# A change to a kernel

A Trainium2 kernel in raw Bass. Each change is traced through the code before it is run; then its result is given, and at the end why.

## The inputs

From the reference program:

~~~python
D_MODEL = 1024
BATCH = 1
SEQ = 256
DEPTH = 2
N_MIXERS = 3
CHUNK = 128
Q_BLOCK = 128
NORM_EPS = 1e-6
MEM_TOKENS = 256
MEM_HEADS = 4
MEM_HEAD_DIM = 128
MEM_WIDTH = MEM_HEADS * MEM_HEAD_DIM
GM_GROUPS = 8
GM_GROUP_DIM = 128
GM_WIDTH = GM_GROUPS * GM_GROUP_DIM
MLA_HEADS = 8
MLA_NOPE = 128
MLA_ROPE = 64
MLA_V = 128
MLA_Q_LORA = 768
MLA_KV_LORA = 256
ROPE_THETA = 10000.0
ML_HEADS = 4
ML_DV = 256
ML_DK = 128
CONV_K = 4
FF_DENSE = 2816
N_EXPERTS = 8
TOP_K = 2
FF_EXPERT = 1792
kernel_name = 'hybrid_gmlp_mla_mlstm_memory_moe_trunk'
~~~

The reference program's inputs, by name, type and shape:

~~~text
x: float32 [1, 256, 1024]
mem: float32 [1, 256, 1024]
positions: int32 [1, 256]
attn_norm: float32 [2, 1024]
mem_norm: float32 [2, 1024]
w_mem_kv: float32 [2, 1024, 1024]
ffn_norm: float32 [2, 1024]
final_norm: float32 [1024]
gm_w_in: float32 [1, 1024, 2560]
gm_v_norm: float32 [1, 1024]
gm_w_s: float32 [1, 8, 128, 128]
gm_b_s: float32 [1, 8, 128]
gm_w_out: float32 [1, 1536, 1024]
mla_w_in: float32 [1, 1024, 1600]
mla_q_norm: float32 [1, 768]
mla_w_uq: float32 [1, 768, 1536]
mla_kv_norm: float32 [1, 256]
mla_w_ukv: float32 [1, 256, 2048]
mla_w_out: float32 [1, 1536, 1024]
ml_w_in: float32 [0, 1024, 3592]
ml_conv_w: float32 [0, 4, 1024]
ml_conv_b: float32 [0, 1024]
ml_gate_b: float32 [0, 8]
ml_h_norm: float32 [0, 1024]
ml_w_out: float32 [0, 1536, 1024]
ff_w_gate: float32 [1, 1024, 2816]
ff_w_up: float32 [1, 1024, 2816]
ff_w_down: float32 [1, 2816, 1024]
moe_w_router: float32 [1, 1024, 8]
moe_b_router: float32 [1, 8]
moe_w_gate: float32 [1, 8, 1024, 1792]
moe_w_up: float32 [1, 8, 1024, 1792]
moe_w_down: float32 [1, 8, 1792, 1024]
~~~

## The kernel

This version passes the check below. Parts that the changes do not touch are left out, as marked.

~~~python
import numpy as np
import concourse.bass as bass
from concourse import mybir
from contextlib import ExitStack
F32 = mybir.dt.float32
F32R = mybir.dt.float32r
I32 = mybir.dt.int32
ALU = mybir.AluOpType
ACT = mybir.ActivationFunctionType
AX = mybir.AxisListType
P = 128
D = 1024
SEQ = 256
NT = SEQ // P
KD = D // P
# ... lines 16 to 27 left out
E = 8
# ... lines 29 to 35 left out
NEG = -1e30
# ... lines 37 to 39 left out
BLOCKS = 2 * E + 2
# ... lines 41 to 44 left out
UNIT = 3584
RAW, SPLIT = 3, 2
# ... lines 47 to 51 left out
        part = float(np.floor(m * 512) / 512 * 2.0 ** int(e))
# ... lines 53 to 55 left out
def build(nc, x, mem, positions, attn_norm, mem_norm, w_mem_kv, ffn_norm, final_norm,
# ... lines 57 to 92 left out
    for h0, n_heads, c0, c1 in ((0, HEADS, NOPE, QK), (0, 4, 0, NOPE), (4, 4, 0, NOPE)):
        units.append((by_head[:, :, h0:h0 + n_heads, c0:c1], QL // P, n_heads * (c1 - c0)))
    U_UQ = [U_QR + 1, U_QR + 2]
    U_UKV = [add(mla_w_ukv[0], 0, KVL // P, c * 1024, 1024) for c in range(2)]
    U_O1 = add_out(mla_w_out[0])
    U_OUT = (U_O0, U_O1)
    U_MOE = len(units)
# ... lines 100 to 104 left out
    def bounds(u):
        k, n = shape_of(u)
        if u < U_FINE:
            return (0, k * n // 2, k * n)
        if u >= U_MOE:
            return tuple(UNIT * i // FINE for i in range(FINE + 1))
        first = [UNIT // 2 * i // (FINE // 2) for i in range(FINE // 2)]
        rest = k * n - UNIT // 2
        return (*first, *(UNIT // 2 + rest * i // (FINE // 2) for i in range(FINE // 2 + 1)))
    def n_pieces(u, it=0):
# ... lines 115 to 117 left out
        for name, count in jobs:
# ... lines 119 to 121 left out
    A_OF = numbered(("q0", 2), ("gv0", 1), ("k0", 2), ("v0", 1), ("gv1", 1), ("gu", 2), ("mix", 2),
# ... lines 123 to 127 left out
    A_V = [A_OF["v0"], A_OF["v1"]]
    A_GV, A_GU = (A_OF["gv0"], A_OF["gv1"]), A_OF["gu"]
    A_MIX = A_OF["mix"]
    A_OUT = [A_OF["out0"], A_OF["out1"]]
    A_FF = [A_OF["ff0"], A_OF["ff1"]]
    A_C = A_OF["c"]
    A_UQ = A_OF["uq"]
    A_UKV = A_OF["ukv"]
    A_RT = A_OF["router"]
    A_MOE = A_OF["experts"]
    T_OF = numbered(("x0", 4), ("mem0", 4), ("ws", 2), ("att0", 8), ("u", 4), ("fn0", 4),
# ... lines 139 to 143 left out
    T_FN = [T_OF["fn0"], T_OF["fn1"]]
    T_FH = [T_OF["fh0"], T_OF["fh1"]]
    T_C, T_ROPE = T_OF["c"], T_OF["rope"]
    T_MOE = T_OF["experts"]
    S_MEM = [0, 4]
    S_LAT = 8
    S_MOE = 14
    slots = nc.dram_tensor("slots", (BLOCKS, P, D), F32, kind="Internal").ap()
    slot_rows = slots.rearrange("b p d -> (b p) d")
    XN_OF = numbered(("x0", 4), ("mem0", 2), ("fn0", 4), ("mem1", 2), ("x1", 4), ("fn1", 4), ("final", NT))
    N_MEM, N_X, N_FN, N_CQ, N_CKV, N_FINAL = (0, 3), (1, 4), (2, 7), 5, 6, 8
# ... lines 155 to 164 left out
        def t_out(self, g):
            return self.t0 + 2 * g + 2 if g < self.n - 1 else self.last_out
    ctx = ExitStack()
    with ctx:
        def sb(name, shape, dt=F32):
            return ctx.enter_context(nc.sbuf_tensor(name, shape, dt))
        def sem(name):
            return ctx.enter_context(nc.semaphore(name))
        raw = sb("raw", [P, RAW * UNIT])
        hi = sb("hi", [P, SPLIT * UNIT], F32R)
        lo = sb("lo", [P, SPLIT * UNIT], F32R)
        xT = [sb(f"xT_{s}", [P, CAT * SEQ], F32R) for s in ("hi", "lo")]
        wk = [sb(f"wk_{s}", [P, 3072], F32R) for s in ("hi", "lo")]
        sel = sb("sel", [P, NT * P], F32R)
# ... lines 179 to 183 left out
        GB1 = sb("GB1", [P, D])
# ... lines 185 to 189 left out
        ones = sb("ones", [P, P])
        tri = sb("tri", [P, P])
        tris = sb("tris", [P, P])
# ... lines 193 to 198 left out
        ssum = sb("ssum", [P, 9, 2])
        rstd = sb("rstd", [P, 9, 2])
# ... lines 201 to 203 left out
        gbs = sb("gbs", [P, NG])
        mx = sb("mx", [P, 14, 4])
        nb = sb("nb", [P, 14, 4])
        den = sb("den", [P, 14, 4])
# ... lines 208 to 214 stand in the diff
        nround = sb("nround", [P, 1], I32)
        slot_of = sb("slot_of", [P, NT, E])
        slot_last = sb("slot_last", [P, NT])
        gate_last = sb("gate_last", [P, NT])
        gate_row = sb("gate_row", [P, 2, NT])
        rowf = sb("rowf", [P, 2, 2, NT])
        row_kept = sb("row_kept", [P, 2, NT], I32)
        row_to = sb("row_to", [P, 2, NT], I32)
        row_from = sb("row_from", [P, 2, NT], I32)
        A = [[ctx.enter_context(nc.psum_tensor(f"A{p}{t}", [P, 512], F32)) for t in range(2)]
             for p in range(2)]
        T = [ctx.enter_context(nc.psum_tensor(f"T{b}", [P, 512], F32)) for b in range(2)]
        S = [ctx.enter_context(nc.psum_tensor(f"S{b}", [P, 512], F32)) for b in range(2)]
# ... lines 228 to 232 left out
        used = sem("used")
        t_done, s_done = sem("t_done"), sem("s_done")
        mixed_done, route_mm, scat_done = sem("mixed_done"), sem("route_mm"), sem("scat_done")
        a_free = [sem(f"a_free{i}") for i in range(2)]
        t_free = [sem(f"t_free{i}") for i in range(2)]
# ... lines 238 to 241 left out
        gb1_in, gb2_in = sem("gb1_in"), sem("gb2_in")
        gbs_in, rope_in, rout_in, mem2_in = sem("gbs_in"), sem("rope_in"), sem("rout_in"), sem("mem2_in")
        consts, ones_set, gain_spread = sem("consts"), sem("ones_set"), sem("gain_spread")
        ssum_done = sem("ssum_done")
        rstd_done = sem("rstd_done")
        pool_step = sem("pool_step")
        xn_done = sem("xn_done")
# ... lines 249 to 252 left out
        rope_ang, rope_cs, rope_done = sem("rope_ang"), sem("rope_cs"), sem("rope_done")
        kr_copied = sem("kr_copied")
        c_ready = sem("c_ready")
# ... lines 256 to 263 stand in the diff
        xs_hi, xs_done = sem("xs_hi"), sem("xs_done")
        act_step = sem("act_step")
        dve_step = sem("dve_step")
        out_done = sem("out_done")
        block = ctx.enter_context(nc.Block())
        xTv = [a[:, :].rearrange("p (k s) -> p k s", s=SEQ) for a in xT]
# ... lines 270 to 272 left out
        xs = [a[:, 0:NT * D].rearrange("p (t d) -> p t d", t=NT) for a in wk]
        ys = [a[:, NT * D:NT * D + D] for a in wk]
        xrow, yrow = R1[:, 0:D], R1[:, D:2 * D]
        xn = R1[:, :].rearrange("p (t d) -> p t d", t=NT)
# ... lines 277 to 281 left out
        xnT = R2[:, :].rearrange("p (k s) -> p k s", k=KD)
# ... lines 283 to 295 left out
        iota = R3[:, 3072:3072 + P]
        sel_end = kr[:, 0].rearrange("p t s -> p (t s)")
        rows_n = R2[:, :].rearrange("p (t d) -> p t d", t=NT)
# ... lines 299 to 302 left out
        junk, junk_v, junk_end = R3[:, 3072:4096], R3[:, 2048:3072], R1[:, D:2 * D]
# ... lines 304 to 309 left out
        def part(ring, u, kk, c0, n):
            at = (u % SPLIT) * UNIT + kk * shape_of(u)[1] + c0
            return ring[:, at:at + n]
# ... lines 313 to 388 left out
        def _(pe):
            def a_job(j):
                if j >= 2:
                    pe.wait_ge(a_free[j % 2], 2 * (j // 2))
                return A[j % 2]
# ... lines 394 to 401 left out
            def split_ready(u, kk, it=0):
                n = shape_of(u)[1]
                columns_ready(u, kk * n, (kk + 1) * n, it)
# ... lines 405 to 410 left out
            def three(out, stat, mov, start, stop):
                nc.tensor.matmul(out, stat[0], mov[1], start=start, stop=False)
                nc.tensor.matmul(out, stat[1], mov[0], start=False, stop=False)
                return nc.tensor.matmul(out, stat[0], mov[0], start=False, stop=stop)
# ... lines 415 to 443 left out
            def transposes(j, blocks):
                bank = t_job(j)
                for i, b in enumerate(blocks):
                    last = nc.tensor.transpose(bank[:, i * P:(i + 1) * P], b, ident[:, :])
                last.then_inc(t_done, 1)
            def transposed(*jobs):
                for j in jobs:
                    pe.wait_ge(t_free[j % 2], 2 * (j // 2 + 1))
            def half_T(src, name, j0, half, parts=2):
                for t in range(NT):
                    pe.wait_ge(xn_done, XN_OF[name] + (2 * half + t + 1 if parts == 2 else t + 1))
                    transposes(j0 + 2 * half + t, [src[:, t, (4 * half + i) * P:(4 * half + i + 1) * P]
                                                   for i in range(4)])
            def attend(a, g, scores):
                if g + 1 < a.n:
                    t, hs, n = a.groups[g + 1]
                    bank = s_job(a.s0 + g + 1)
                    for i, hd in enumerate(hs):
                        last = scores(bank[:, i * n:(i + 1) * n], hd, t, n)
                    last.then_inc(s_done, 1)
                if 0 <= g < a.n:
                    pe.wait_ge(prob_done, a.s0 + g + 1)
                    transposes(a.t_prob(g), [PP[:, g % 2, i * P:(i + 1) * P] for i in range(4)])
                if g >= 1:
                    t, hs, n = a.groups[g - 1]
                    transposed(a.t_prob(g - 1))
                    bank = t_job(a.t_out(g - 1))
                    nk = n // P
                    for i, hd in enumerate(hs):
                        for b in range(nk):
                            at = (i * nk + b) * P
                            last = nc.tensor.matmul(bank[:, i * P:(i + 1) * P],
                                                    a.values[:, b, hd * P:(hd + 1) * P],
                                                    PPT[:, (g - 1) % 2, at:at + P],
                                                    start=b == 0, stop=b == nk - 1)
                    last.then_inc(t_done, 1)
# ... lines 480 to 482 left out
            def lat_scores(out, hd, t, n):
                nc.tensor.matmul(out, qn[:, hd, t * P:(t + 1) * P], kn[:, hd, 0:n],
                                 start=True, stop=False)
                return nc.tensor.matmul(out, qrT[:, hd // 2, t * P:(t + 1) * P],
# ... lines 487 to 495 stand in the diff
                        pair[c] = a_job(A_OUT[layer] + c)
                    project(U_OUT[layer][r][c], pair[c], xTv, OUT_ROWS[r], r == 0, r == 2,
                            inside.get(i))
            def nothing():
# ... lines 500 to 665 left out
            def rows_8():
                attend(att, 0, lat_scores)
                transposed(mem_heads[1].t_out(2), mem_heads[1].t_out(3))
            def rows_0():
                attend(att, 3, lat_scores)
# ... lines 671 to 716 stand in the diff
                for b in range(2):
                    j = tj + b
                    pe.wait_ge(t_free[j % 2], ve * PER_T + 2 * (j // 2))
                    for i in range(4):
# ... lines 721 to 727 stand in the diff
            bank = s_job(S_MOE)
            for t in range(NT):
                last = nc.tensor.transpose(bank[:, t * P:(t + 1) * P], sel_end[:, t * P:(t + 1) * P], ident[:, :])
# ... lines 731 to 807 left out
            scatter(0)
            scatter(1)
        @block.scalar
# ... lines 811 to 817 stand in the diff
                if u in (U_QR, *U_UQ):
# ... lines 819 to 825 stand in the diff
                    act_copy(piece(hi, SPLIT, u, i), piece(raw, RAW, u, i)).then_inc(hi_done, 1)
            def square_sums(n, src, n_cols=D, c0=0, scratch=junk):
                for t in range(NT):
                    if n or t:
                        act.wait_ge(ssum_done, 2 * n + t)
                    nc.scalar.activation(scratch[:, 0:n_cols], src[:, t, c0:c0 + n_cols], ACT.Square,
                                         accum_out=ssum[:, n, t:t + 1]).then_inc(ssum_done, 1)
            def t_bank(j, n=4):
                act.wait_ge(t_done, j + 1)
                return T[j % 2][:, 0:n * P].rearrange("p (k s) -> p k s", k=n)
# ... lines 836 to 871 left out
            def scaled(n, t):
                return rstd[:, n, t:t + 1]
# ... lines 874 to 924 left out
            def residual_in(j0):
                for j in (j0, j0 + 1):
                    act.wait_ge(a_free[j % 2], 2 * (j // 2 + 1))
# ... lines 928 to 1028 left out
            for t in range(NT):
                act_copy(qrT[:, :, t * P:(t + 1) * P], t_bank(T_ROPE + t)
                         ).then_inc(t_free[(T_ROPE + t) % 2], 2)
            j = T_ROPE + 2
            act.wait_ge(t_done, j + 1)
            act_copy(krT[:, :, :].rearrange("p b s -> p (b s)"), T[j % 2][:, :]).then_inc(t_free[j % 2], 2)
            attend(att, 4, mem_scale(1))
            att = lat_heads
            attend(att, -1, lat_scale)
            split(U_UKV[0] + 2)
            keys_values(1)
# ... lines 1040 to 1069 stand in the diff
                    act.wait_ge(t_done, it * PER_T + j + 1)
                    act_copy(xg[0][:, b * 512:(b + 1) * 512], T[j % 2][:, :]).then_inc(t_free[j % 2], 1)
            def output_rows(c, ve):
                act.wait_ge(used, ve * MU + U_MOE)
# ... lines 1074 to 1080 left out
            def silu(c, ve):
# ... lines 1082 to 1085 left out
                for b in range(2):
                    nc.scalar.activation(esilu[:, b * EN:(b + 1) * EN], A[j % 2][b][:, 0:EN], ACT.Silu
                                         ).then_inc(a_free[j % 2], 1)
            def hidden_hi(c, tj, ve):
                for n, blocks in enumerate((4, 3)):
                    j, at = tj + n, (7 * c + 4 * n) * P
                    act.wait_ge(t_done, ve * PER_T + j + 1)
# ... lines 1093 to 1098 stand in the diff
            act.wait_ge(route_done, 1)
            rounds = act.value_load(nround[0:1, 0:1], min_val=E, max_val=2 * E)
            U, t1 = U_MOE, T_MOE + 2
            with act.Fori(0, rounds) as ve:
# ... lines 1103 to 1124 left out
            for t in range(NT):
# ... lines 1126 to 1128 left out
                if t:
                    act.wait_ge(ssum_done, 2 * N_FINAL + 1)
                nc.scalar.activation(junk_end, h[:, t, :], ACT.Square,
                                     accum_out=ssum[:, N_FINAL, t:t + 1]).then_inc(ssum_done, 1)
        @block.vector
        def _(dve):
            steps = [0]
            def step(ins):
# ... lines 1137 to 1144 stand in the diff
                                            ).then_inc(lo_done, 1)
            def normalise(n, src, dst, gain):
                dve.wait_ge(rstd_done, n + 1)
                for t in range(NT):
                    nc.vector.scalar_tensor_tensor(dst[:, t, :], src[:, t, :], rstd[:, n, t:t + 1],
                                                   gain[:, :], ALU.mult, ALU.mult).then_inc(xn_done, 1)
            def times_gain(half, gain):
                cols = slice(half * 512, (half + 1) * 512)
                times_row(half, gain[:, cols])
            def times_row(half, row):
                cols = slice(half * 512, (half + 1) * 512)
# ... lines 1156 to 1209 left out
            def add_residual(j, c0, n, u):
                dve.wait_ge(used, u + 1)
                for t in range(NT):
                    nc.vector.tensor_tensor(h[:, t, c0:c0 + n], A[j % 2][t][:, 0:n], h[:, t, c0:c0 + n],
                                            ALU.add).then_inc(a_free[j % 2], 1)
            def added(j):
                dve.wait_ge(a_free[j % 2], 2 * (j // 2 + 1))
# ... lines 1217 to 1458 left out
            split(U_UKV[1] + 2)
            (a0, a1), (b0, b1), (c0, c1) = U_OUT[1]
            for stages, u in (((1,), a0), ((2, 3), a1), ((4,), b0), ((5, 6), b1)):
# ... lines 1462 to 1518 stand in the diff
                                            ALU.subtract).then_inc(t_free[j % 2], 1)
            def output_lo(c):
                dve.wait_ge(y_hi, c + 1)
                cols = slice(c * 512, (c + 1) * 512)
                nc.vector.tensor_tensor(ys[1][:, cols], S[(S_MOE + c) % 2][:, :], ys[0][:, cols].bitcast(F32),
                                        ALU.subtract).then_inc(s_free[(S_MOE + c) % 2], 1)
# ... lines 1525 to 1527 left out
            def add_outputs(t):
                for c in range(2):
                    s = S_MOE + 2 + 2 * t + c
                    dve.wait_ge(scat_done, 2 * t + c + 1)
                    cols = slice(c * 512, (c + 1) * 512)
                    nc.vector.scalar_tensor_tensor(h[:, t, cols], S[s % 2][:, :], gate_last[:, t:t + 1],
                                                   h[:, t, cols], ALU.mult, ALU.add).then_inc(s_free[s % 2], 1)
            def multiply(c, ve, t_before):
# ... lines 1536 to 1539 left out
                for b in range(2):
                    cols = slice(b * EN, (b + 1) * EN)
                    nc.vector.tensor_tensor(ehid[:, cols], A[ju % 2][b][:, 0:EN], esilu[:, cols],
                                            ALU.mult).then_inc(a_free[ju % 2], 1)
            def hidden_lo(c, tj, ve):
                for n, blocks in enumerate((4, 3)):
                    j, at = tj + n, (7 * c + 4 * n) * P
                    dve.wait_ge(t_free[j % 2], ve * PER_T + 2 * (j // 2) + 1)
# ... lines 1548 to 1583 stand in the diff
                split(U + 2, ve)
                split(U + 3, ve)
                split(U + 4, ve)
# ... lines 1587 to 1616 left out
        def _(pool):
            steps = [0]
            def step(ins):
                steps[0] += 1
                ins.then_inc(pool_step, 1)
                pool.wait_ge(pool_step, steps[0])
            def gain(dst, vector, done, n=D):
                pool.dma_start(dst, vector.partition_broadcast(P)).then_inc(done, 16)
            def inverse_rms(out, sums, n_values, done, cols):
                step(nc.gpsimd.tensor_scalar(out, sums, 1.0 / n_values, EPS, ALU.mult, ALU.add))
                nc.gpsimd.tensor_tensor(out, out, mhalf[:, 0:cols], ALU.pow).then_inc(done, 1)
            def norm(n, n_values=D):
                pool.wait_ge(ssum_done, 2 * n + 2)
                inverse_rms(rstd[:, n, :], ssum[:, n, :], n_values, rstd_done, NT)
# ... lines 1631 to 1634 left out
            step(nc.gpsimd.affine_select(out=ident[:, :], in_=ident[:, :], pattern=[[-1, P]],
                                         compare_op=ALU.not_equal, fill=1.0, base=0, channel_multiplier=1))
            step(nc.gpsimd.affine_select(out=tri[:, :], in_=tri[:, :], pattern=[[1, P]],
                                         compare_op=ALU.is_ge, fill=0.0, base=0, channel_multiplier=-1))
            step(nc.gpsimd.affine_select(out=tris[:, :], in_=tris[:, :], pattern=[[1, P]],
# ... lines 1640 to 1646 stand in the diff
            nc.gpsimd.memset(sel[:, :].bitcast(F32), 0.0).then_inc(zero_set, 1)
            pool.wait_ge(xn_done, XN_OF["mem0"])
            gain(GB2[:, :], ffn_norm[0], gb2_in)
            pool.dma_start(gbs[:, :], gm_b_s[0].rearrange("g t -> t g"),
                           allow_slow_non_contiguous=True).then_inc(gbs_in, 16)
            pool.dma_start(posi[:, :], positions.rearrange("a (t p) -> p (a t)", p=P),
                           allow_slow_non_contiguous=True).then_inc(rope_in, 16)
# ... lines 1654 to 1659 stand in the diff
            inverse_rms(vrs[:, :, :].rearrange("p t g -> p (t g)"), vss[:, :, :].rearrange("p t g -> p (t g)"),
                        P, vrs_done, NT * NG)
            pool.wait_ge(vn_done, NT)
            gain(GB1[:, :], mem_norm[1], gb1_in)
            norm(N_FN[0])
            pool.wait_ge(xn_done, XN_OF["mem1"])
            gain(GB2[:, :], attn_norm[1], gb2_in)
            j = A_FF[1] + 7
            pool.wait_ge(a_free[j % 2], 2 * (j // 2 + 1))
# ... lines 1669 to 1671 left out
            pool.wait_ge(xn_done, XN_OF["x1"])
            gain(GB1[:, 0:QL], mla_q_norm[0], gb1_in)
            gain(GB1[:, QL:D], mla_kv_norm[0], gb1_in)
            norm(N_CQ, QL)
# ... lines 1676 to 1686 stand in the diff
            pool.wait_ge(row_to_set, 1)
            for k in range(2):
# ... lines 1689 to 1695 stand in the diff
            pool.wait_ge(y_stored, rounds * 16 + 16)
            step(nc.gpsimd.tensor_tensor(row_from[:, :, :], row_to[:, :, :], row_kept[:, :, :], ALU.mult))
            for k in range(2):
# ... lines 1699 to 1723 left out
~~~

## The check

Each version is built for the chip and then run in the instruction-level simulator with its race detector on. The run must end, and the outputs must be finite and agree with the reference within bounds. A version can fail by a data race, a semaphore race, a deadlock, NaN or inf, wrong values, a read of memory that it has not written, or a refusal by the build. The simulator fills memory that was never written with NaN and refuses most reads of bytes that still belong to an earlier tile.

## Change 1, to the kernel above

~~~diff
--- before.py
+++ after.py
@@ -208,7 +208,12 @@
         rden = sb("rden", [P, 14, 4])
         wr = sb("wr", [P, KD, E])
         br = sb("br", [P, E])
-        prio = sb("prio", [P, E])
+        lane = sb("lane", [P, E])
+        gcol = sb("gcol", [P, KD])
+        top = sb("top", [P, NT, 8])
+        which = sb("which", [P, NT, 8], mybir.dt.uint32)
+        half_sum = sb("half_sum", [P, NT, 2])
+        ahead = sb("ahead", [P, NT, E])
         rt = sb("rt", [P, 12, NT, E])
         r1 = sb("r1", [P, 10, NT])
         rsm = sb("rsm", [P, NT * 32])
@@ -256,8 +261,10 @@
         rt_exp_in, rt_exp = sem("rt_exp_in"), sem("rt_exp")
         mask_done, route_done = sem("mask_done"), sem("route_done")
         sel_done, sel_turned, selT_set = sem("sel_done"), sem("sel_turned"), sem("selT_set")
-        zero_set, zero_in, row_to_set, row_from_set = (sem("zero_set"), sem("zero_in"), sem("row_to_set"),
-                                                       sem("row_from_set"))
+        zero_set, zero_in, row_to_set = sem("zero_set"), sem("zero_in"), sem("row_to_set")
+        tile_out, half_summed, rstd_0, gcol_in = (sem("tile_out"), sem("half_summed"), sem("rstd_0"),
+                                                  sem("gcol_in"))
+        router_set, ahead_set = sem("router_set"), sem("ahead_set")
         rows_ready, xg_in, xrow_in = sem("rows_ready"), sem("xg_in"), sem("xrow_in")
         y_stored, y_back = sem("y_stored"), sem("y_back")
         y_hi = sem("y_hi")
@@ -487,9 +494,9 @@
                                         krT[:, hd % 2, 0:n], start=False, stop=True)
             def emptied(j):
                 pe.wait_ge(a_free[j % 2], 2 * (j // 2 + 1))
-            def out_projection(layer, stages, inside):
+            def out_projection(layer, stages, inside, count=6):
                 pair = [None, None]
-                for i in range(6):
+                for i in range(count):
                     r, c = i // 2, i % 2
                     stages[i]()
                     if r == 0:
@@ -671,46 +678,68 @@
                 transposed(att.t_out(0), att.t_out(1))
             def rows_4():
                 attend(att, 6, lat_scores)
-                transposed(att.t_out(3), att.t_out(4))
-            out_projection(1, (rows_8, nothing, rows_0, nothing, rows_4, nothing),
+                transposed(att.t_out(3))
+            out_projection(1, (rows_8, nothing, rows_0, nothing),
                            {0: {3: lambda: attend(att, 1, lat_scores)}, 1: {2: stage_2},
                             2: {2: lambda: transposed(att.t_out(2)),
                                 3: lambda: attend(att, 4, lat_scores)},
-                            3: {2: lambda: attend(att, 5, lat_scores)},
-                            4: {2: lambda: transposed(att.t_out(5))},
-                            5: {3: lambda: half_T(xn, "fn1", T_FN[1], 0)}})
-            pair = a_job(A_RT)
-            pe.wait_ge(rout_in, 32)
-            for half in range(2):
+                            3: {2: lambda: attend(att, 5, lat_scores)}}, 4)
+            def turn_h(t, half):
+                j = A_OUT[1] + half
+                pe.wait_ge(a_free[j % 2], 2 * (j // 2) + t + 1)
+                transposes(T_FN[1] + 2 * t + half,
+                           [h[:, t, (4 * half + i) * P:(4 * half + i + 1) * P] for i in range(4)])
+            def logits(t, half):
+                transposed(T_FN[1] + 2 * t + half)
+                if t == 0 and half == 0:
+                    a_job(A_RT)
+                    pe.wait_ge(router_set, 1)
+                for kk in range(4 * half, 4 * half + 4):
+                    last = nc.tensor.matmul(A[A_RT % 2][t][:, 0:E], xnT[:, kk, t * P:(t + 1) * P], wr[:, kk, :],
+                                            start=kk == 0, stop=kk == KD - 1)
                 if half:
-                    half_T(xn, "fn1", T_FN[1], 1)
-                transposed(T_FN[1] + 2 * half, T_FN[1] + 2 * half + 1)
-                for t in range(NT):
-                    for kk in range(4 * half, 4 * half + 4):
-                        last = nc.tensor.matmul(pair[t][:, 0:E], xnT[:, kk, t * P:(t + 1) * P],
-                                                wr[:, kk, :], start=kk == 0, stop=kk == KD - 1)
-            last.then_inc(route_mm, 1)
-            pair = a_job(A_RT + 1)
+                    last.then_inc(route_mm, 1)
+            rows_4()
+            pair = [A[(A_OUT[1] + c) % 2] for c in range(2)]
+            beside = {(1, 0, 0): lambda: (transposed(att.t_out(4)), turn_h(0, 0)),
+                      (1, 0, 2): lambda: (transposed(att.t_out(5)), turn_h(0, 1)),
+                      (1, 1, 2): lambda: turn_h(1, 0),
+                      (1, 1, 3): lambda: (logits(0, 0), logits(0, 1))}
+            for t in range(NT):
+                for c in range(2):
+                    u = U_OUT[1][2][c]
+                    for kk in range(4):
+                        if (t, c, kk) in beside:
+                            beside[t, c, kk]()
+                        if t == 0:
+                            split_ready(u, kk)
+                        last = three(pair[c][t][:, :], [a[:, 4 + kk, t * P:(t + 1) * P] for a in xTv],
+                                     (part(hi, u, kk, 0, 512), part(lo, u, kk, 0, 512)), False, kk == 3)
+                    last.then_inc(used if t else tile_out, 1)
+            logits(1, 0)
+            turn_h(1, 1)
+            pair, total = a_job(A_RT + 1), A[A_RT % 2][0][:, E:2 * E]
+            mask = rt[:, 0]
             pe.wait_ge(mask_done, 1)
-            mask = rt[:, 0]
             nc.tensor.matmul(pair[0][:, 0:E], tris[:, :], mask[:, 0, :], start=True, stop=True)
             nc.tensor.matmul(pair[1][:, 0:E], ones[:, :], mask[:, 0, :], start=True, stop=False)
-            nc.tensor.matmul(pair[1][:, 0:E], tris[:, :], mask[:, 1, :], start=False, stop=True)
-            nc.tensor.matmul(pair[0][:, E:2 * E], ones[:, :], mask[:, 0, :], start=True, stop=False)
-            nc.tensor.matmul(pair[0][:, E:2 * E], ones[:, :], mask[:, 1, :], start=False,
-                             stop=True).then_inc(route_mm, 1)
+            nc.tensor.matmul(total, ones[:, :], mask[:, 0, :], start=True, stop=False)
+            logits(1, 1)
+            pe.wait_ge(mask_done, 2)
+            nc.tensor.matmul(pair[1][:, 0:E], tris[:, :], mask[:, 1, :], start=False, stop=True
+                             ).then_inc(route_mm, 1)
+            nc.tensor.matmul(total, ones[:, :], mask[:, 1, :], start=False, stop=True
+                             ).then_inc(route_mm, 1)
             def gather(tj):
                 for b in range(2):
                     bank = t_job(tj + b)
                     for i in range(4):
                         d = 4 * b + i
-                        n = 0
-                        for src in (xs[1], xs[0]):
-                            for t in range(NT):
-                                last = nc.tensor.matmul(bank[:, i * P:(i + 1) * P],
-                                                        src[:, t, d * P:(d + 1) * P],
-                                                        sel[:, t * P:(t + 1) * P], start=n == 0, stop=n == 3)
-                                n += 1
+                        for n, (src, t) in enumerate(((xs[0], 0), (xs[1], 0), (xs[0], 1), (xs[1], 1))):
+                            if b == 0 and i == 0 and n == 3:
+                                pe.wait_ge(xs_done, NT)
+                            last = nc.tensor.matmul(bank[:, i * P:(i + 1) * P], src[:, t, d * P:(d + 1) * P],
+                                                    sel[:, t * P:(t + 1) * P], start=n == 0, stop=n == 3)
                     last.then_inc(t_done, 1)
             def turn_rows(tj, ve):
                 pe.wait_ge(xrow_in, ve * 16 + 16)
@@ -721,7 +750,8 @@
                         last = nc.tensor.transpose(T[j % 2][:, i * P:(i + 1) * P],
                                                    xrow[:, (4 * b + i) * P:(4 * b + i + 1) * P], ident[:, :])
                     last.then_inc(t_done, 1)
-            pe.wait_ge(xs_done, NT)
+            pe.wait_ge(xs_done, 1)
+            pe.wait_ge(xs_hi, NT)
             pe.wait_ge(sel_done, 1)
             gather(T_MOE)
             pe.wait_ge(sel_done, 2)
@@ -811,7 +841,7 @@
         def _(act):
             def act_copy(out, in_):
                 return nc.scalar.activation(out, in_, ACT.Copy)
-            def split(u, it=0):
+            def split(u, it=0, ids=None):
                 n = len(bounds(u)) - 1
                 if u < U_MOE:
                     act.wait_ge(raw_full[u % RAW], 16 * (u // RAW + 1))
@@ -819,7 +849,7 @@
                     act.wait_ge(blocks_in[u % RAW], 16 * (QL // P - 1))
                 if u >= SPLIT:
                     act.wait_ge(used, it * MU + u - SPLIT + 1)
-                for i in range(n):
+                for i in range(n) if ids is None else ids:
                     if u >= U_MOE and i % (n // 2) == 0:
                         act.wait_ge(half_full[u % RAW][i // (n // 2)],
                                     it * (16 * MU // RAW) + 16 * ((u - U_MOE) // RAW + 1))
@@ -1040,30 +1070,46 @@
             attend(att, 0, lat_scale)
             split(U_UKV[1] + 2)
             (a0, a1), (b0, b1), (c0, c1) = U_OUT[1]
-            for stages, u in (((1,), a0), ((2, 3), a1), ((4,), b0), ((5, 6), b1), ((), c0)):
+            for stages, u in (((1,), a0), ((2, 3), a1), ((4,), b0), ((5, 6), b1)):
                 for g in stages:
                     attend(att, g, lat_scale)
                 split(u + 2)
-            def router_in(half):
-                for t in range(NT):
-                    j = T_FN[1] + 2 * half + t
-                    act_copy(xnT[:, 4 * half:4 * half + 4, t * P:(t + 1) * P], t_bank(j)
-                             ).then_inc(t_free[j % 2], 2)
-            router_in(0)
-            residual_in(A_OUT[1])
-            square_sums(N_FN[1], h)
-            router_in(1)
-            act.wait_ge(rstd_done, N_FN[1] + 1)
-            for t in range(NT):
+            def router_in(t, half):
+                j = T_FN[1] + 2 * t + half
+                act_copy(xnT[:, 4 * half:4 * half + 4, t * P:(t + 1) * P], t_bank(j)
+                         ).then_inc(t_free[j % 2], 2)
+            def half_square(t, half):
+                j, n = A_OUT[1] + half, N_FN[1]
+                act.wait_ge(a_free[j % 2], 2 * (j // 2) + t + 1)
+                if half or t:
+                    act.wait_ge(half_summed, t + half)
+                if t:
+                    act.wait_ge(ssum_done, 2 * n + t)
+                done = ssum_done if half else half_summed
+                nc.scalar.activation(junk[:, half * 512:(half + 1) * 512], h[:, t, half * 512:(half + 1) * 512],
+                                     ACT.Square, accum_out=half_sum[:, t, half:half + 1]).then_inc(done, 1)
+            def rows_hi(t):
+                act.wait_ge(xn_done, XN_OF["fn1"] + 2 * t + 2)
+                if t:
+                    act.wait_ge(rstd_done, N_FN[1] + 1)
+                else:
+                    act.wait_ge(rstd_0, 1)
                 nc.scalar.activation(xs[0][:, t, :], xn[:, t, :], ACT.Copy, scale=scaled(N_FN[1], t)
                                      ).then_inc(xs_hi, 1)
-            act.wait_ge(route_mm, 1)
-            for t in range(NT):
-                nc.scalar.activation(rows_n[:, t, :], xn[:, t, :], ACT.Copy, scale=scaled(N_FN[1], t)
-                                     ).then_inc(rows_ready, 1)
+            router_in(0, 0)
+            half_square(0, 0)
+            router_in(0, 1)
+            half_square(0, 1)
+            rows_hi(0)
+            half_square(1, 0)
+            router_in(1, 0)
+            split(U_MOE, 0, (0,))
+            half_square(1, 1)
+            router_in(1, 1)
+            rows_hi(1)
+            split(U_MOE, 0, (1, 2, 3))
             act.wait_ge(rt_exp_in, 1)
             nc.scalar.activation(r1[:, 3, :], r1[:, 2, :], ACT.Exp).then_inc(rt_exp, 1)
-            split(c1 + 2)
             def gathered_hi(tj, it):
                 for b in range(2):
                     j = tj + b
@@ -1093,6 +1139,11 @@
                     act_copy(hT[0][:, at:at + blocks * P], T[j % 2][:, 0:blocks * P]
                              ).then_inc(t_free[j % 2], 1)
             gathered_hi(T_MOE, 0)
+            split(U_MOE + 1)
+            act.wait_ge(route_mm, NT)
+            for t in range(NT):
+                nc.scalar.activation(rows_n[:, t, :], xn[:, t, :], ACT.Copy, scale=scaled(N_FN[1], t)
+                                     ).then_inc(rows_ready, 1)
             act.wait_ge(rows_ready, NT)
             act.wait_ge(sel_turned, 1)
             act_copy(selT[:, :], S[S_MOE % 2][:, 0:NT * P]).then_inc(selT_set, 1)
@@ -1137,8 +1188,8 @@
                 steps[0] += 1
                 ins.then_inc(dve_step, 1)
                 dve.wait_ge(dve_step, steps[0])
-            def split(u, it=0):
-                for i in range(len(bounds(u)) - 1):
+            def split(u, it=0, ids=None):
+                for i in range(len(bounds(u)) - 1) if ids is None else ids:
                     dve.wait_ge(hi_done, n_pieces(u, it) + i + 1)
                     nc.vector.tensor_tensor(piece(lo, SPLIT, u, i), piece(raw, RAW, u, i),
                                             piece(hi, SPLIT, u, i).bitcast(F32), ALU.subtract
@@ -1462,57 +1513,71 @@
                 for g in stages:
                     lat_stage(g)
                 split(u + 2)
-            dve.wait_ge(gb1_in, 80)
-            add_residual(A_OUT[1], 0, 512, c0)
-            added(A_OUT[1])
-            times_gain(0, GB1)
-            split(c0 + 2)
-            add_residual(A_OUT[1] + 1, 512, 512, c1)
-            added(A_OUT[1] + 1)
-            times_gain(1, GB1)
-            def bc(a):
-                return a.unsqueeze(2).to_broadcast([P, NT, E])
-            mask, lg, eq, oh1, oh2, g = (rt[:, i] for i in range(6))
-            j = A_RT
-            dve.wait_ge(rstd_done, N_FN[1] + 1)
-            dve.wait_ge(rout_in, 32)
-            dve.wait_ge(route_mm, 1)
-            for t in range(NT):
-                last = nc.vector.scalar_tensor_tensor(lg[:, t, :], A[j % 2][t][:, 0:E],
-                                                      rstd[:, N_FN[1], t:t + 1], br[:, :], ALU.mult, ALU.add)
-            last.then_inc(a_free[j % 2], 2)
-            dve.wait_ge(a_free[j % 2], 2 * (j // 2 + 1))
-            pr = prio[:, :].unsqueeze(1).to_broadcast([P, NT, E])
-            for i, oh in enumerate((oh1, oh2)):
-                step(nc.vector.tensor_reduce(r1[:, i, :], lg, AX.X, ALU.max))
-                step(nc.vector.tensor_tensor(eq, lg, bc(r1[:, i, :]), ALU.is_equal))
-                step(nc.vector.tensor_tensor(eq, eq, pr, ALU.mult))
-                step(nc.vector.tensor_reduce(r1[:, 9, :], eq, AX.X, ALU.max))
-                step(nc.vector.tensor_tensor(oh, eq, bc(r1[:, 9, :]), ALU.is_equal))
-                if i == 0:
-                    step(nc.vector.scalar_tensor_tensor(lg, oh, NEG, lg, ALU.mult, ALU.add))
-            nc.vector.tensor_tensor(r1[:, 2, :], r1[:, 1, :], r1[:, 0, :], ALU.subtract).then_inc(rt_exp_in, 1)
-            nc.vector.tensor_tensor(mask, oh1, oh2, ALU.add).then_inc(mask_done, 1)
-            for t in range(NT):
+            def add_tile(t, c):
+                j = A_OUT[1] + c
+                if t:
+                    dve.wait_ge(used, U_OUT[1][2][c] + 1)
+                else:
+                    dve.wait_ge(tile_out, c + 1)
+                cols = slice(c * 512, (c + 1) * 512)
+                nc.vector.tensor_tensor(h[:, t, cols], A[j % 2][t][:, :], h[:, t, cols], ALU.add
+                                        ).then_inc(a_free[j % 2], 1)
+            def gain_tile(t, c):
+                j = A_OUT[1] + c
+                dve.wait_ge(a_free[j % 2], 2 * (j // 2) + t + 1)
+                cols = slice(c * 512, (c + 1) * 512)
+                nc.vector.tensor_tensor(xn[:, t, cols], h[:, t, cols], GB1[:, cols], ALU.mult).then_inc(xn_done, 1)
+            def rows_lo(t):
                 dve.wait_ge(xs_hi, t + 1)
                 nc.vector.scalar_tensor_tensor(xs[1][:, t, :], xn[:, t, :], rstd[:, N_FN[1], t:t + 1],
                                                xs[0][:, t, :].bitcast(F32), ALU.mult, ALU.subtract
                                                ).then_inc(xs_done, 1)
+            mask, lg, oh1, oh2 = (rt[:, i] for i in (0, 1, 3, 4))
+            def choose(t):
+                j = A_RT
+                if t:
+                    dve.wait_ge(rstd_done, N_FN[1] + 1)
+                else:
+                    dve.wait_ge(rstd_0, 1)
+                dve.wait_ge(route_mm, t + 1)
+                nc.vector.scalar_tensor_tensor(lg[:, t, :], A[j % 2][t][:, 0:E], rstd[:, N_FN[1], t:t + 1],
+                                               br[:, :], ALU.mult, ALU.add).then_inc(a_free[j % 2], 1)
+                dve.wait_ge(a_free[j % 2], 2 * (j // 2) + t + 1)
+                step(nc.vector.max(top[:, t, :], lg[:, t, :]))
+                step(nc.vector.max_index(which[:, t, :], top[:, t, :], lg[:, t, :]))
+                step(nc.vector.tensor_tensor(rt[:, 3:5, t, :], lane[:, :].unsqueeze(1).to_broadcast([P, 2, E]),
+                                             which[:, t, 0:2].unsqueeze(2).to_broadcast([P, 2, E]), ALU.is_equal))
+                nc.vector.tensor_tensor(mask[:, t, :], oh1[:, t, :], oh2[:, t, :], ALU.add).then_inc(mask_done, 1)
+            add_tile(0, 0)
+            add_tile(0, 1)
+            dve.wait_ge(gb1_in, 80)
+            gain_tile(0, 0)
+            gain_tile(0, 1)
+            add_tile(1, 0)
+            gain_tile(1, 0)
+            rows_lo(0)
+            add_tile(1, 1)
+            dve.wait_ge(rout_in, 32)
+            choose(0)
+            gain_tile(1, 1)
+            choose(1)
+            dve.wait_ge(mask_done, NT)
+            dve.wait_ge(consts, 2)
             j = A_RT + 1
-            dve.wait_ge(route_mm, 2)
+            dve.wait_ge(route_mm, NT + 1)
             for t in range(NT):
-                step(nc.vector.scalar_tensor_tensor(slot_of[:, t, :], A[j % 2][t][:, 0:E], 1e4,
-                                                    mask[:, t, :], ALU.add, ALU.mult))
-            nc.vector.tensor_reduce(r1[:, 7, 0:1], A[j % 2][0][:, E:2 * E], AX.X, ALU.max
-                                    ).then_inc(a_free[j % 2], 2)
-            dve.wait_ge(a_free[j % 2], 2 * (j // 2 + 1))
-            step(nc.vector.tensor_scalar(slot_of[:, :, :], slot_of[:, :, :], -1e4, None, ALU.add))
-            def one_hot(dst, slots):
-                for t in range(NT):
-                    last = nc.vector.tensor_scalar(dst[:, t * P:(t + 1) * P], iota, slots(t), None, ALU.is_equal)
-                last.then_inc(sel_done, 1)
-            def gathered_lo(tj, it):
-                for b in range(2):
+                last = nc.vector.tensor_scalar(sel[:, t * P:(t + 1) * P], iota, A[j % 2][t][:, 0:1],
+                                               mask[:, t, 0:1], ALU.is_equal, ALU.mult)
+            last.then_inc(sel_done, 1)
+            dve.wait_ge(route_mm, NT + 2)
+            for t in range(NT):
+                nc.vector.tensor_copy(ahead[:, t, :], A[j % 2][t][:, 0:E]).then_inc(a_free[j % 2], 1)
+            nc.vector.tensor_reduce(r1[:, 7, 0:1], A[A_RT % 2][0][:, E:2 * E], AX.X, ALU.max).then_inc(ahead_set, 1)
+            dve.wait_ge(ahead_set, 1)
+            nc.vector.tensor_tensor(r1[:, 2, :], top[:, :, 1], top[:, :, 0], ALU.subtract).then_inc(rt_exp_in, 1)
+            rows_lo(1)
+            def gathered_lo(tj, it, banks=(0, 1)):
+                for b in banks:
                     j, cols = tj + b, slice(b * 512, (b + 1) * 512)
                     dve.wait_ge(t_free[j % 2], it * PER_T + 2 * (j // 2) + 1)
                     nc.vector.tensor_tensor(xg[1][:, cols], T[j % 2][:, :], xg[0][:, cols].bitcast(F32),
@@ -1548,36 +1613,22 @@
                     nc.vector.tensor_tensor(hT[1][:, at:at + blocks * P], T[j % 2][:, 0:blocks * P],
                                             hT[0][:, at:at + blocks * P].bitcast(F32), ALU.subtract
                                             ).then_inc(t_free[j % 2], 1)
-            dve.wait_ge(consts, 2)
-            one_hot(sel, lambda t: slot_of[:, t, 0:1])
-            step(nc.vector.tensor_scalar(r1[:, 7, 1:2], r1[:, 7, 0:1], P + 0.5, float(E), ALU.is_gt, ALU.mult))
-            nc.vector.tensor_scalar(nround[:, :], r1[:, 7, 1:2], float(E), None, ALU.add).then_inc(route_done, 1)
-            step(nc.vector.tensor_scalar(r1[:, 8, 0:1], r1[:, 7, 1:2], -float(P) / E, None, ALU.mult))
-            step(nc.vector.tensor_scalar(slot_last[:, :], slot_of[:, :, E - 1], r1[:, 8, 0:1], None, ALU.add))
-            dve.wait_ge(t_done, T_ROPE + 3)
-            one_hot(sel_end, lambda t: slot_last[:, t:t + 1])
+            split(U_MOE, 0, (0,))
+            gathered_lo(T_MOE, 0, (0,))
+            split(U_MOE, 0, (1, 2))
+            gathered_lo(T_MOE, 0, (1,))
+            split(U_MOE, 0, (3,))
+            split(U_MOE + 1)
             dve.wait_ge(rt_exp, 1)
             step(nc.vector.tensor_scalar(r1[:, 4, :], r1[:, 3, :], 1.0, None, ALU.add))
             step(nc.vector.reciprocal(r1[:, 5, :], r1[:, 4, :]))
             step(nc.vector.tensor_tensor(r1[:, 6, :], r1[:, 3, :], r1[:, 5, :], ALU.mult))
-            gathered_lo(T_MOE, 0)
-            split(c1 + 2)
-            rowv, rowk = rt[:, 6], rt[:, 7:9]
-            step(nc.vector.tensor_scalar(rowv, slot_of[:, :, :], P - 0.5, float(P * (E - 1)), ALU.is_gt, ALU.mult))
-            step(nc.vector.tensor_tensor(rowv, rowv, slot_of[:, :, :], ALU.add))
-            step(nc.vector.scalar_tensor_tensor(rowv, pr, -float(P), rowv, ALU.mult, ALU.add))
-            for k, oh in enumerate((oh1, oh2)):
-                step(nc.vector.tensor_tensor(rowk[:, k], oh, rowv, ALU.mult))
-                step(nc.vector.tensor_reduce(rowf[:, 0, k], rowk[:, k], AX.X, ALU.add))
-            nc.vector.tensor_scalar(row_to[:, :, :], rowf[:, 0], float(P * (E + 1)), None, ALU.add
-                                    ).then_inc(row_to_set, 1)
-            step(nc.vector.tensor_scalar(r1[:, 8, 1:2], r1[:, 7, 1:2], float(P), -float(P), ALU.mult, ALU.add))
-            step(nc.vector.tensor_scalar(rowf[:, 1], rowf[:, 0], r1[:, 8, 1:2], None, ALU.is_lt))
-            nc.vector.tensor_copy(row_kept[:, :, :], rowf[:, 1]).then_inc(row_from_set, 1)
+            dve.wait_ge(row_to_set, 1)
             step(nc.vector.tensor_tensor(gate_row[:, :, :], rowf[:, 1], r1[:, 5:7, :], ALU.mult))
             step(nc.vector.tensor_tensor(r1[:, 0, :], oh1[:, :, E - 1], r1[:, 5, :], ALU.mult))
             step(nc.vector.tensor_tensor(r1[:, 1, :], oh2[:, :, E - 1], r1[:, 6, :], ALU.mult))
             step(nc.vector.tensor_tensor(gate_last[:, :], r1[:, 0, :], r1[:, 1, :], ALU.add))
+            dve.wait_ge(route_done, 1)
             rounds = dve.value_load(nround[0:1, 0:1], min_val=E, max_val=2 * E)
             U, t1 = U_MOE, T_MOE + 2
             with dve.Fori(0, rounds) as ve:
@@ -1640,7 +1691,7 @@
                                          compare_op=ALU.is_gt, fill=0.0, base=0, channel_multiplier=-1))
             step(nc.gpsimd.affine_select(out=cmask[:, :], in_=cmask[:, :], pattern=[[-1, P]],
                                          compare_op=ALU.is_ge, fill=NEG, base=0, channel_multiplier=1))
-            nc.gpsimd.iota(prio[:, :], pattern=[[-1, E]], base=E, channel_multiplier=0,
+            nc.gpsimd.iota(lane[:, :], pattern=[[1, E]], base=0, channel_multiplier=0,
                            allow_small_or_imprecise_dtypes=True).then_inc(consts, 1)
             norm(N_MEM[0])
             norm(N_X[0])
@@ -1654,6 +1705,8 @@
             pool.dma_start(freq[:, :], rope_freq.partition_broadcast(P)).then_inc(rope_in, 16)
             pool.dma_start(wr[:, :, :], moe_w_router[0].rearrange("(k p) e -> p k e", p=P)).then_inc(rout_in, 16)
             pool.dma_start(br[:, :], moe_b_router[0].partition_broadcast(P)).then_inc(rout_in, 16)
+            pool.dma_start(gcol[:, :], ffn_norm[1].rearrange("(k p) -> p k", p=P),
+                           allow_slow_non_contiguous=True).then_inc(gcol_in, 16)
             pool.wait_ge(xn_done, XN_OF["fn0"])
             gain(GB1[:, :], gm_v_norm[0], gb1_in)
             pool.wait_ge(vss_done, 1)
@@ -1676,11 +1729,48 @@
             norm(N_CKV, KVL)
             pool.wait_ge(t_done, T_ROPE + 2)
             gain(GB1[:, :], ffn_norm[1], gb1_in)
+            pool.wait_ge(gcol_in, 16)
+            pool.wait_ge(rout_in, 32)
+            nc.gpsimd.tensor_tensor(wr[:, :, :], wr[:, :, :], gcol[:, :].unsqueeze(2).to_broadcast([P, KD, E]),
+                                    ALU.mult).then_inc(router_set, 1)
             pool.wait_ge(t_done, T_FN[1])
             gain(GB2[:, :], final_norm, gb2_in)
-            norm(N_FN[1])
+            n = N_FN[1]
+            for t in range(NT):
+                pool.wait_ge(half_summed, t + 1)
+                pool.wait_ge(ssum_done, 2 * n + t + 1)
+                step(nc.gpsimd.tensor_tensor(ssum[:, n, t:t + 1], half_sum[:, t, 0:1], half_sum[:, t, 1:2], ALU.add))
+                inverse_rms(rstd[:, n, t:t + 1], ssum[:, n, t:t + 1], D, rstd_done if t else rstd_0, 1)
             nc.gpsimd.iota(iota, pattern=[[1, P]], base=0, channel_multiplier=0,
                            allow_small_or_imprecise_dtypes=True).then_inc(consts, 1)
+            mask, oh = rt[:, 0], rt[:, 3:5]
+            pool.wait_ge(mask_done, NT)
+            pool.wait_ge(ahead_set, 1)
+            step(nc.gpsimd.tensor_scalar(r1[:, 7, 1:2], r1[:, 7, 0:1], P + 0.5, float(E), ALU.is_gt, ALU.mult))
+            nc.gpsimd.tensor_scalar(nround[:, :], r1[:, 7, 1:2], float(E), None, ALU.add).then_inc(route_done, 1)
+            step(nc.gpsimd.tensor_scalar(slot_of[:, :, :], ahead[:, :, :], 1e4, None, ALU.add))
+            step(nc.gpsimd.tensor_tensor(slot_of[:, :, :], slot_of[:, :, :], mask, ALU.mult))
+            step(nc.gpsimd.tensor_scalar(slot_of[:, :, :], slot_of[:, :, :], -1e4, None, ALU.add))
+            step(nc.gpsimd.tensor_scalar(r1[:, 8, 0:1], r1[:, 7, 1:2], -float(P) / E, None, ALU.mult))
+            step(nc.gpsimd.tensor_scalar(slot_last[:, :], slot_of[:, :, E - 1], r1[:, 8, 0:1], None, ALU.add))
+            pool.wait_ge(t_done, T_ROPE + 3)
+            for t in range(NT):
+                last = nc.gpsimd.tensor_scalar(sel_end[:, t * P:(t + 1) * P], iota, slot_last[:, t:t + 1], None,
+                                               ALU.is_equal)
+            last.then_inc(sel_done, 1)
+            rowv, rowk = rt[:, 6], rt[:, 7:9]
+            step(nc.gpsimd.tensor_scalar(rowv, slot_of[:, :, :], P - 0.5, float(P * (E - 1)), ALU.is_gt, ALU.mult))
+            step(nc.gpsimd.tensor_tensor(rowv, rowv, slot_of[:, :, :], ALU.add))
+            step(nc.gpsimd.tensor_scalar(rt[:, 5, 0, :], lane[:, :], float(P), None, ALU.mult))
+            step(nc.gpsimd.tensor_tensor(rowv, rowv, rt[:, 5, 0, :].unsqueeze(1).to_broadcast([P, NT, E]), ALU.add))
+            step(nc.gpsimd.tensor_tensor(rowk, oh, rowv.unsqueeze(1).to_broadcast([P, 2, NT, E]), ALU.mult))
+            for n in (4, 2):
+                step(nc.gpsimd.tensor_tensor(rowk[:, :, :, 0:n], rowk[:, :, :, 0:n], rowk[:, :, :, n:2 * n], ALU.add))
+            step(nc.gpsimd.tensor_tensor(rowf[:, 0], rowk[:, :, :, 0], rowk[:, :, :, 1], ALU.add))
+            step(nc.gpsimd.tensor_scalar(row_to[:, :, :], rowf[:, 0], float(P), None, ALU.add))
+            step(nc.gpsimd.tensor_scalar(r1[:, 8, 1:2], r1[:, 7, 1:2], float(P), float(P * (E - 1)), ALU.mult, ALU.add))
+            step(nc.gpsimd.tensor_scalar(row_kept[:, :, :], rowf[:, 0], r1[:, 8, 1:2], None, ALU.is_lt))
+            nc.gpsimd.tensor_scalar(rowf[:, 1], rowf[:, 0], r1[:, 8, 1:2], None, ALU.is_lt).then_inc(row_to_set, 1)
             pool.wait_ge(zero_in, 16 * (BLOCKS - 1))
             pool.wait_ge(y_stored, 16)
             pool.wait_ge(rows_ready, NT)
@@ -1689,7 +1779,6 @@
                 for t in range(NT):
                     pool.indirect_dma_start(slot_rows, bass.IndirectOffsetOnAxis(row_to[:, k, t:t + 1], 0),
                                             rows_n[:, t, :], None).then_inc(xg_in, 16)
-            pool.wait_ge(row_from_set, 1)
             pool.wait_ge(route_done, 1)
             rounds = pool.value_load(nround[0:1, 0:1], min_val=E, max_val=2 * E)
             pool.wait_ge(xg_in, 16 * 2 * NT)
~~~

### Trace

1. Hunks in order.
- Buffers: `prio` becomes `lane`; `gcol`, `top`, `which`, `half_sum` and `ahead` are added, a few hundred bytes.
- Semaphores: `row_from_set` goes; `tile_out`, `half_summed`, `rstd_0`, `gcol_in`, `router_set` and `ahead_set` come.
- PE: `out_projection` stops after 4 of 6 units; the last row block runs tile by tile into banks `A[p][t]`; `h` replaces `xn` in the transposes; logits and counts are split per tile; `gather` is reordered.
- ACT: `split` takes `ids`; squares go by halves; `rows_hi`, `rows_n` and the expert splits move.
- DVE: per-tile adds, `max`/`max_index`, `sel` straight from PSUM; row arithmetic leaves.
- Pool: `lane` iota, `gcol` DMA, scaling of `wr`, per-tile rstd, and the slot and row arithmetic.

2. Projection split. Units a0, a1, b0, b1 run in `out_projection(..., 4)`, opening with `r == 0` and never stopping. The new loop continues with `False, kk == 3` in `A[(A_OUT[1] + c) % 2][t]`, stationary rows `4 + kk`. Is t=1 ready? The old code took `t_out(3), t_out(4)` at the start and `t_out(5)` at kk=2. Now t=0 needs only `t_out(3)`, the 4-head group; (1,0,0) takes 4 and (1,0,2) takes 5. The tile 1 groups hold two heads each, so that fits.

3. `used` increments only at t=1, in order c0, c1, while t=0 increments `tile_out` to 1 and 2. `split(U_MOE)` needs `used >= c0 + 1`, which comes after both tiles of c0, so the ring slot is free. PE calls `split_ready` only at t=0; tile 1 reads the same bytes.

4. `add_tile(0, c)` reads `A[p][0]` while PE writes `A[p][1]`. Those are separate PSUM tensors of 512 fp32 each, one 2 KiB bank, so the bank-collision rule in the Trainium skill's PSUM page is not touched. For base B = 2*(j//2), `a_free` goes to B+1 and B+2, which matches the waits of `turn_h`, `half_square` and `gain_tile`.

5. Logits. At (1,1,3) PE runs `logits(0,0)`, whose `a_job(A_RT)` wants both adds of the earlier same-parity job. With two A_OUT jobs before it, that is `add_tile(1,0)`, which needs only `used` for c0, already given. `router_set` follows Pool's product `wr * gcol`, after `gcol_in` 16 and `rout_in` 32. So h·(gain·w), scaled later by rstd, is the old value.

6. Does `total` damage the logits? It sits in `A[A_RT % 2][0][:, E:2 * E]`, the bank of logits tile 0. Its `start=True` clears bits over the bank, but that logits group is closed, and `mask_done >= 1` follows `choose(0)`, which has read it. `logits(1,1)` runs between the two halves of `total`, but in bank `A[..][1]`. The second half therefore accumulates correctly, and likewise `pair[1]`.

7. `a_free` for A_RT is complete after `choose(1)`, yet `total` is read later. Could an expert matmul overwrite it? DVE reduces `total`, increments `ahead_set`, waits on it, and only then issues `rows_lo(1)`. PE's first `gather` waits `xs_done >= NT` before moving on to the experts. That ordering covers the read.

8. `route_mm` reaches 1, 2 (logits), 3 (`pair[1]`), 4 (`total`). DVE waits t+1, NT+1 = 3, NT+2 = 4. ACT waits NT = 2 before `rows_n` overwrites R2, which is also `xnT`; logits(1,1) is by then done and PE matmuls complete in program order.

9. Deadlock walk.
- DVE: adds of tile 0, gains, `add_tile(1,0)`, gain, then `rows_lo(0)`, needing ACT's `rows_hi(0)`, needing `xn_done` +2 and `rstd_0`.
- Pool gives `rstd_0` from `half_summed` 1 and `ssum_done` 2n+1, both tile 0 squares.
- PE's `turn_h(1,0)` needs `add_tile(1,0)` and the T bank that `router_in(0,0)` frees.
- ACT's `half_square(1,1)` needs `add_tile(1,1)`, which needs `used` for c1; PE reaches that without DVE's `choose`.
- `choose(0)` gives mask 1, PE continues, `router_in(1,1)` frees logits(1,1), `choose(1)` gives mask 2.
- ACT reaches `rt_exp_in` after `rows_hi(1)`, so `rows_lo(1)` is fed.
No cycle appears.

10. `half_square` counts: half_summed 1, ssum 2n+1, half_summed 2, ssum 2n+2. Tile 1 rewrites `junk` only after those waits. `iota` shares R3 columns 3072:3200 with `junk`; Pool writes it after `ssum_done` 2n+2, so all squares have landed.

11. Earlier overwrites of R1, R2, R3 and wk: does attention still read there? `rows_4` issues the last attention matmul before t0c0. Every writer waits on `tile_out`, on an add after it, or on `t_done` of a transpose issued later on PE, so PE's reads are over. DVE and ACT finish their stages earlier too: PE waited on their `prob_done`, `t_free` and `a_free` increments before its last attention matmuls.

12. `choose`: `max` over 8 values, `max_index` into uint32, then an equality with `lane` in fp32. The Trainium skill's VectorE page says integers convert to fp32, exact for 0..7. `max`, `max_index` and the equality each use `step`. `lane` was written by Pool long before the `rstd_0` increment that DVE waits on, with stepped Pool instructions between.

13. `sel` takes two fp32 pointer scalars, one in PSUM. The same skill pages require equal dtypes and do not count pointer scalars as PSUM tensor inputs. (iota == rank) * mask equals the old -1e4 trick. Whether the zero-fill DMA has finished reading `sel` rests on left-out queue lines.

14. `sel_done` now has two incrementers. Could Pool's arrive first? Pool waits `ahead_set`, from a DVE instruction after the `sel` one on a FIFO queue, so DVE's is first. Pool also reads `iota` after `ahead_set`, and DVE had waited `consts >= 2`.

15. Row arithmetic. Old: slot + over + P*e - P*E + P*(E+1). New: slot + over + P*e + P, equal. The threshold moves by P*E: `P * (E - 1)` against `-P`. The tree adds 4, 2, then 0 and 1. All operands are SBUF, as GpSimd demands; `ahead` was copied out of PSUM first. `row_to_set` is on the last instruction, and DVE waits it before `rowf[:, 1]`.

16. `route_done` comes from Pool; DVE adds the wait before `value_load`. `gather` reads `xs[1]` tile 1 only at n == 3, after `xs_done` 2. DVE's split pieces 0; 1,2; 3 follow ACT's order 0; 1,2,3, with `hi_done` rising alike.

17. No fault was found on the printed lines. The riskiest access is the late read of `total` in a bank already marked free, closed by `dve.wait_ge(ahead_set, 1)` before `rows_lo(1)` and PE's `pe.wait_ge(xs_done, NT)`. The remaining doubt is the unseen zero-fill reader of `sel`, now that DVE writes it before its U_MOE split. The forecast is a pass.

Verdict before the run: it passes the check (chance of passing: 76 in 100).

### Result

The version passed the check. It also gave the right result on a Trainium2 chip.

## Why change 1 passed

A near version failed with a data race:

~~~text
PsumBankConflict: PSUM bank conflict (core 0): DVE READ(A10) and the earlier PE WRITE(A10) both use PSUM bank 2, partitions 0-31, and nothing orders them: the earlier instruction is PE instruction #2771 and engine DVE is only synchronized with PE instructions through #2770.
Prior Instruction I-3809 :  PE Matmult out=[dt.float32@A10_set+8:[[512, 128], [1, 8]]] in=[dt.float32@rt_set+8:[[192, 128], [1, 8]], dt.float32@ones_set:[[128, 128], [1, 128]]] start_tensor_calc=False stop_tensor_calc=True tile_size=(128, 128) tile_position=(0, 0)  update:S[route_mm]++1
[cut]
~~~

From that version to this one (the hunks that bear on the fault; one other is left out):

~~~diff
--- before.py
+++ after.py
@@ -719,15 +719,15 @@
             logits(1, 0)
             turn_h(1, 1)
-            pair = a_job(A_RT + 1)
+            pair, total = a_job(A_RT + 1), A[A_RT % 2][0][:, E:2 * E]
             mask = rt[:, 0]
             pe.wait_ge(mask_done, 1)
             nc.tensor.matmul(pair[0][:, 0:E], tris[:, :], mask[:, 0, :], start=True, stop=True)
             nc.tensor.matmul(pair[1][:, 0:E], ones[:, :], mask[:, 0, :], start=True, stop=False)
-            nc.tensor.matmul(pair[0][:, E:2 * E], ones[:, :], mask[:, 0, :], start=True, stop=False)
+            nc.tensor.matmul(total, ones[:, :], mask[:, 0, :], start=True, stop=False)
             logits(1, 1)
             pe.wait_ge(mask_done, 2)
             nc.tensor.matmul(pair[1][:, 0:E], tris[:, :], mask[:, 1, :], start=False, stop=True
                              ).then_inc(route_mm, 1)
-            nc.tensor.matmul(pair[0][:, E:2 * E], ones[:, :], mask[:, 1, :], start=False, stop=True
+            nc.tensor.matmul(total, ones[:, :], mask[:, 1, :], start=False, stop=True
                              ).then_inc(route_mm, 1)
             def gather(tj):
@@ -1576,6 +1572,6 @@
             dve.wait_ge(route_mm, NT + 2)
             for t in range(NT):
-                nc.vector.tensor_copy(ahead[:, t, :], A[j % 2][t][:, 0:E])
-            nc.vector.tensor_reduce(r1[:, 7, 0:1], A[j % 2][0][:, E:2 * E], AX.X, ALU.max).then_inc(ahead_set, 1)
+                nc.vector.tensor_copy(ahead[:, t, :], A[j % 2][t][:, 0:E]).then_inc(a_free[j % 2], 1)
+            nc.vector.tensor_reduce(r1[:, 7, 0:1], A[A_RT % 2][0][:, E:2 * E], AX.X, ALU.max).then_inc(ahead_set, 1)
             dve.wait_ge(ahead_set, 1)
             nc.vector.tensor_tensor(r1[:, 2, :], top[:, :, 1], top[:, :, 0], ALU.subtract).then_inc(rt_exp_in, 1)
~~~

The place most easily broken is the DVE write of `sel`. After `dve.wait_ge(route_mm, NT + 1)`, that is 3, it reads `A[j % 2][t][:, 0:1]` straight from PSUM, while PE still has the last `total` matmul to run, the one that raises `route_mm` to 4. In the near version that matmul wrote `pair[0][:, E:2 * E]`, the bank of `pair[0][:, 0:E]`. The message fits this pair: a PE write at `A10_set+8` with `start_tensor_calc=False`, `stop_tensor_calc=True` and `update:S[route_mm]++1`, and a DVE read of A10 ordered only through the PE instruction before it. The DVE instruction is not printed, so the `sel` read with t=0 is likely.

The columns are disjoint, but the PSUM page guards by bank and quadrant, not by address, and the message applies that rule. Here `total` is `A[A_RT % 2][0][:, E:2 * E]`, the logits bank of tile 0. DVE's read of that bank in `choose(0)` precedes `mask_done` 1, which PE waits for before the first `total` matmul. The next DVE read of the bank is the `tensor_reduce` after `dve.wait_ge(route_mm, NT + 2)`. Between its waits for 3 and 4 the only PSUM that DVE reads is `pair`, whose last matmul is the one that gives 3.

The trace in hindsight. The forecast was right. Steps 6 to 8 carried it: `mask_done` orders `choose(0)` before `total`, the late read is ordered before the experts, and `route_mm` reaches 1, 2, 3, 4. The gap is that no step asked which bank PE writes between counts 3 and 4 while DVE makes `sel`; step 17 named the late read of `total` instead, a different risk of the same relocation. Step 2's head counts per group, step 5's same-parity job and step 13's zero-fill reader rest on left-out lines. The run settles that zero-fill doubt for the simulator, and the correct chip result agrees.

To carry over. When a reader's semaphore wait is lowered so that it starts before the producer's last matmul, list every PSUM bank which that remaining matmul writes and check that the early reader touches none of them, even at other columns.
